# A change to a kernel

A Trainium2 kernel in Tile. Each change is traced through the code before it is run; then its result is given, and at the end why.

## The inputs

From the reference program:

~~~python
D_MODEL = 1024
BATCH = 1
SEQ = 1024
DEPTH = 2
N_MIXERS = 2
N_ATTN_LAYERS = (DEPTH + 1) // 2
N_POOL_LAYERS = DEPTH // 2
N_HEADS = 8
HEAD_DIM = D_MODEL // (2 * N_HEADS)
V_DIM = 2 * HEAD_DIM
QK_WIDTH = 2 * N_HEADS * HEAD_DIM
ROT_DIM = HEAD_DIM // 4
ROPE_THETA = 500000.0
Q_BLOCK = 128
SUBLN_EPS = 1e-5
POOL_WINDOWS = (2, 4, 8, 16)
N_POOL_GROUPS = len(POOL_WINDOWS)
POOL_GROUP_DIM = D_MODEL // N_POOL_GROUPS
N_GROUPS = 4
EXPERTS_PER_GROUP = 8
N_EXPERTS = N_GROUPS * EXPERTS_PER_GROUP
TOP_K = 2
D_EXPERT = D_MODEL // 2
MOE_BLOCK = 128
ROUTER_BIAS_SCALE = 0.01
DEEPNORM_ALPHA = (2 * DEPTH) ** 0.25
DEEPNORM_BETA = (8 * DEPTH) ** -0.25
LN_EPS = 1e-5
CHUNK = 64
EPS = 1e-6
ROPE_THETA_2 = 10000.0
RET_HEADS = 4
RET_HEAD_DIM = 64
RET_WIDTH = RET_HEADS * RET_HEAD_DIM
MLA_HEADS = 8
MLA_NOPE = 64
MLA_ROPE = 32
MLA_V = 64
MLA_WIDTH = MLA_HEADS * MLA_V
MLA_Q_RANK = 256
MLA_KV_RANK = 128
GLA_HEADS = 4
GLA_DK = 32
GLA_DV = 64
GLA_KWIDTH = GLA_HEADS * GLA_DK
def setup_inputs(seed=0):
    out = dict(first_inputs(seed))
    for name, value in second_inputs(seed + 1).items():
        if name != "x":
            out[name + "_2"] = value
    return out
def setup_inputs(seed=0):
    import zlib
    import numpy as np
    out = dict(_drawn_inputs(seed))
    spreads = {}
    factors = {'attn_lk1': 3.566,
     'attn_lq2': 4.2,
     'attn_sub_g': 4.379,
     'pool_scale': 6.112,
     'moe_b_grp_router': 6.973,
     'moe_b_exp_router': 5.045,
     'norm_w_2': 6.9,
     'ada_b_2': 2.87,
     'mla_q_norm_2': 8.0,
     'w_uq_2': 2.723,
     'mla_kv_norm_2': 8.0,
     'gla_b_g2_2': 8.0,
     'gla_norm_2': 8.0,
     'final_norm_2': 2.874}
    for name, (base, spread) in spreads.items():
        noise = np.random.default_rng([zlib.crc32(name.encode()), seed]).standard_normal(out[name].shape)
        drawn = base * np.exp(spread * noise) if base else spread * noise
        out[name] = jnp.asarray(drawn.astype(out[name].dtype))
    for name, factor in factors.items():
        out[name] = (out[name] * factor).astype(out[name].dtype)
    return out
~~~

## The kernel

This version passes the check below. Parts that the changes do not touch are left out, as marked.

~~~python
import math
from contextlib import ExitStack
import numpy as np
import concourse.bass as bass
import concourse.tile as tile
from concourse import mybir
from concourse.bass import ds
F32 = mybir.dt.float32
F32R = mybir.dt.float32r
BF16 = mybir.dt.bfloat16
I32 = mybir.dt.int32
AF = mybir.ActivationFunctionType
ALU = mybir.AluOpType
AX = mybir.AxisListType
PSUM = bass.MemoryType.PSUM
S = 1024
D = 1024
P = 128
NT = S // P
KD = D // P
NH = 8
# ... lines 22 to 53 left out
    same = ch[:, None] == ch[None, :]
# ... lines 55 to 57 left out
class Ctx:
# ... lines 59 to 61 left out
    def name(self, s):
        self.n += 1
        return f"{s}_{self.n}"
    def split(self, src, hi, lo, hi_eng="act"):
        nc = self.nc
        if hi_eng == "act":
            nc.scalar.activation(hi, src, AF.Copy)
        elif hi_eng == "dve":
            nc.vector.tensor_copy(hi, src)
        else:
            nc.gpsimd.tensor_copy(hi, src)
        (nc.gpsimd if hi_eng == "pool" else nc.vector).tensor_tensor(lo, src, hi.bitcast(F32), op=ALU.subtract)
# ... lines 74 to 78 left out
    def transpose_split(self, src, hi, lo, ps, scale=None):
        nc = self.nc
        for g in range(2):
            tp = ps.tile([P, 4, P], F32, tag="tp", name=self.name("tp"))
# ... lines 83 to 85 left out
    def load_raw(self, view, pool, tag):
        raw = pool.tile([P, 2048], F32, tag=tag, name=self.name("wraw"))
        a, b = view.shape[1:]
        raw = raw.rearrange("p (a b) -> p a b", b=b)
        self.nc.sync.dma_start(raw, view)
        return raw
    def split_w(self, raw, pool, tag, lo_eng=None):
        a, b = raw.shape[1:]
        w = pool.tile([P, 2, a, b], F32R, tag=tag, name=self.name("wcut"))
        hi, lo = w[:, 0], w[:, 1]
        self.nc.scalar.activation(hi, raw, AF.Copy)
        (lo_eng or self.nc.vector).tensor_tensor(lo, raw, hi.bitcast(F32), op=ALU.subtract)
# ... lines 98 to 102 left out
class Weights:
    def __init__(self, g, slots, cut):
        self.g, self.cut = g, cut
        self.use(slots)
    def use(self, slots, turn=0):
        self.slots, self.turn = slots, turn
    def load(self, view):
        raw = self.g.load_raw(view, *self.slots[self.turn % len(self.slots)])
        self.turn += 1
        return raw
    def split(self, raw, lo_eng=None):
        return self.g.split_w(raw, *self.cut, lo_eng)
def phase_qkv(g, x_in, v_sb, fill):
# ... lines 116 to 118 left out
    with tc.tile_pool(name="p1", bufs=1) as p1, tc.tile_pool(name="p1w", bufs=2) as pw, \
         tc.tile_pool(name="p1ps", bufs=2, space=PSUM) as ps:
# ... lines 121 to 131 left out
        for b in range(4):
            for wi, dst in ((0, qd), (1, kd)):
                c0 = wi * D + b * 256
                raw, first = piece(c0) if first is None else first, None
# ... lines 136 to 175 left out
            raw = piece(c0)
# ... lines 177 to 184 left out
class Attention:
# ... lines 186 to 212 left out
    def spare(self):
# ... lines 214 to 216 left out
    def load(self, h):
        g, nc, a = self.g, self.g.nc, self.g.a
        qk = self.qk[h] = []
        for m in range(2):
            r = 2 * h + m
            q, kh, kl = (self.pk[h % 2].tile([P, S], F32R, tag=f"{n}{m}", name=g.name(n)) for n in ("q", "kh", "kl"))
            nc.sync.dma_start(q.bitcast(F32), a["qd"][r].rearrange("s d t -> (s d) t"))
            for half in range(2):
                nc.sync.dma_start(kh[64 * half:64 * half + 64].bitcast(F32), a["kd"][r, 0])
                nc.sync.dma_start(kl[64 * half:64 * half + 64].bitcast(F32), a["kd"][r, 1])
            qk.append((q, kh, kl))
    def tile(self):
        return self.PS.tile([P, S], F32, tag="S", name=self.g.name("S"))
    def scores(self, h, i):
        g, nc, B = self.g, self.g.nc, self.g.nc.vector
# ... lines 232 to 263 left out
        B.scalar_tensor_tensor(f, sm[0], self.nlam, f, op0=ALU.mult, op1=ALU.mult)
# ... lines 265 to 314 left out
    def turn_out(self, h):
        nc, o = self.g.nc, self.oraw.pop(h)
        tp = self.tile()
# ... lines 318 to 320 left out
    def run(self, oT, fill):
        g, tc = self.g, self.g.tc
        self.oT = oT
        with tc.tile_pool(name="p2k", bufs=1) as pk, tc.tile_pool(name="p2c", bufs=1) as pc, tc.tile_pool(name="p2p", bufs=2) as self.pp, \
             tc.tile_pool(name="p2ps", bufs=4, space=PSUM) as self.PS:
            self.pk.append(pk)
            self.lambdas(pc)
            self.last = pc.tile([P, NT], F32, name="osq_last")
            st = {}
            order = (("long", 0, 0), ("long", 1, 1), ("short", 2, 2), ("short", 0, 0), ("long", 2, 1), ("short", 1, 1))
            for n in range(4 * NH + 2):
                for kind, step, lag in order:
                    u = n - lag
                    if not 0 <= u < 4 * NH:
                        continue
                    h, k = divmod(u, 4)
                    i = k if kind == "short" else 7 - k
                    if step == 0:
                        if kind == "long" and k == 0:
                            if h + 1 < NH:
                                self.load(h + 1)
                            self.oraw[h] = self.pp.tile([P, NT, P], F32, tag="oraw", name=g.name("oraw"))
                            self.s0[h] = self.pp.tile([P, NT], F32, tag="s0", name=g.name("s0"), bufs=3)
                            fill(h)
                        st[kind, u] = self.scores(h, i)
                    elif step == 1:
                        st[kind, u] = self.turn(st[kind, u], i)
                    else:
                        self.out(st.pop((kind, u)), h, i)
                        if kind == "short" and k == 3:
                            self.norm(h)
                if n % 4 == 3 and n >= 7:
                    self.turn_out(n // 4 - 1)
            self.turn_out(NH - 1)
ALPHA = 4.0 ** 0.25
def layer_norm(g, pool, z, dst, gb, eps=1e-5):
# ... lines 357 to 369 left out
def spread_norm(g, pool, z, gb, eps=1e-5):
# ... lines 371 to 384 left out
def load_gb(g, pool, tag, layer, n):
    gb = pool.tile([P, 2, D], F32, tag=tag, name=g.name("gb"))
    for j, a in enumerate((g.a["ln_g"], g.a["ln_b"])):
        g.nc.sync.dma_start(gb[:, j], a[layer, n:n + 1].broadcast_to([P, D]))
    return gb
class Moe:
    def __init__(self, g, layer, wp, pool, h, hd, yd):
        self.g, self.l, self.wp, self.rt, self.h, self.hd, self.yd = g, layer, wp, pool, h, hd, yd
# ... lines 393 to 400 left out
        wg, wu, wd = (a[n][layer] for n in ("moe_w_gate", "moe_w_up", "moe_w_down"))
        rows = lambda w, kb: w[kb * 512:kb * 512 + 512].rearrange("(k p) c -> p k c", p=P)
        cols = lambda w, n: w[:, n * 512:n * 512 + 512].rearrange("(k p) c -> p k c", p=P)
        self.views, self.raws = [], []
# ... lines 405 to 410 left out
        for _ in range(n):
# ... lines 412 to 416 left out
    def turn(self, t, ps, pool):
# ... lines 418 to 420 left out
        for q in range(2):
            tp = ps.tile([P, 4, P], F32, tag="tp", name=g.name("tp"))
# ... lines 423 to 429 left out
        lp = ps.tile([P, 512], F32, tag="tp", name=g.name("lp"))
# ... lines 431 to 436 left out
    def temp(self, pool, lead, T, trail, n, dt=F32):
        lead, trail = tuple(lead), tuple(trail)
# ... lines 439 to 441 left out
        return x[:, 0:math.prod(shape)].rearrange(f"p ({' '.join(names)}) -> p {' '.join(names)}", **dict(zip(names, shape)))
# ... lines 443 to 453 left out
    def route(self, t0, t1, pool, ps):
        g, nc = self.g, self.g.nc
        T, B = t1 - t0, nc.vector
        ts = slice(t0, t1)
        lg = self.lg[:, ts]
        if t0 == 0:
# ... lines 460 to 463 left out
            self.idx = pool.tile([P, 2, 32], I32, name=g.name("idx"))
            self.sg = pool.tile([P, 32], F32, name=g.name("sg"))
            self.sums(ps, "tb", bufs=2)
# ... lines 467 to 490 left out
        if t1 == NT:
            self.slots()
# ... lines 493 to 496 left out
        B.tensor_reduce(gp, gx, axis=AX.X, op=ALU.add)
# ... lines 498 to 502 left out
        B.tensor_scalar(dp, dl, 1.0, None, op0=ALU.add)
# ... lines 504 to 507 left out
        if t1 == NT:
# ... lines 509 to 518 left out
            self.nround = pool.tile([P, 1], I32, name=g.name("nround"))
            B.tensor_copy(self.nround, rn)
    def sums(self, ps, tag, **kw):
        self.tb, self.tg = (ps.tile([P, n, 32], F32, tag=tag, name=self.g.name("tb"), **kw) for n in (2, 1))
    def windows(self, pool, t0, t1):
        g, B, T, ts = self.g, self.g.nc.vector, t1 - t0, slice(t0, t1)
# ... lines 525 to 532 left out
        self.sum(self.tb, A, Bm[:, :, :, 0:2], t0, t1)
# ... lines 534 to 543 left out
    def slots(self):
        self.g.nc.vector.tensor_scalar(self.idx, self.tb, 2.0 * S, None, op0=ALU.add)
    def slot_gates(self):
        self.g.nc.vector.tensor_copy(self.sg, self.tg[:, 0])
    def gather(self, xg, idx):
        self.g.nc.gpsimd.indirect_dma_start(out=xg, out_offset=None, in_=self.hd,
            in_offset=bass.IndirectOffsetOnAxis(ap=idx, axis=0), bounds_check=S - 1, oob_is_err=False)
    def x_t(self, xg, pool, ps):
        g = self.g
        xh = pool.tile([P, KD, P], F32R, tag="xgh", name=g.name("xgh"))
        xl = pool.tile([P, KD, P], F32R, tag="xgl", name=g.name("xgl"))
        g.transpose_split(xg.rearrange("p (k d) -> p k d", d=P), xh, xl, ps)
        return xh, xl
    def gate_up(self, wg, wu, x, pool, ps, lo_eng=None):
        g, nc = self.g, self.g.nc
        acc = [ps.tile([P, 512], F32, tag=f"acc{j}", name=g.name("gu")) for j in range(2)]
        for kb in range(2):
            for j, w in enumerate((wg, wu)):
                if w is None:
                    wh, wl = self.next_w(lo_eng)
                else:
                    wh, wl = self.wp.split(self.wp.load(w[kb * 512:kb * 512 + 512].rearrange("(k p) c -> p k c", p=P)))
                for k in range(4):
                    kk = 4 * kb + k
                    g.mm3(acc[j], x[0][:, kk], x[1][:, kk], wh[:, k], wl[:, k], kk == 0, kk == KD - 1)
# ... lines 569 to 572 left out
    def down(self, wd, sg, gate, yidx, pool, ps, no_dep):
# ... lines 574 to 576 left out
        tp = ps.tile([P, 4, P], F32, tag="tp", name=g.name("tp"))
        sv = sg.rearrange("p (k d) -> p k d", d=P)
        for k in range(4):
            nc.tensor.transpose(tp[:, k], sv[:, k], g.ident)
        g.split(tp, hh, hl)
        y = pool.tile([P, D], F32, tag="yo", name=g.name("yo"))
        for n in range(2):
            if wd is None:
                wh, wl = self.next_w()
            else:
                wh, wl = self.wp.split(self.wp.load(wd[:, n * 512:n * 512 + 512].rearrange("(k p) c -> p k c", p=P)))
# ... lines 588 to 590 left out
            if n == 0:
                nc.scalar.activation(y[:, 0:512], acc, AF.Copy, scale=gate)
            else:
                nc.vector.tensor_scalar(y[:, 512:1024], acc, gate, None, op0=ALU.mult)
        st = nc.gpsimd.indirect_dma_start(out=self.yd, out_offset=bass.IndirectOffsetOnAxis(ap=yidx, axis=0), in_=y, in_offset=None,
                                          bounds_check=2 * S - 1, oob_is_err=False)
        if no_dep is not None:
# ... lines 598 to 604 stand in the diff
        with tc.tile_pool(name=g.name("moex"), bufs=1, **near) as xp, tc.tile_pool(name=g.name("moe"), bufs=2, **near) as pool, \
             tc.tile_pool(name=g.name("moeps"), bufs=2, space=PSUM, **near) as ps:
            xgs = [xp.tile([P, D], F32, name=g.name("xg")) for _ in range(2)]
            for x in xgs:
                nc.gpsimd.memset(x, 0.0)
            no_dep = []
            self.gather(xgs[0], self.idx[:, 0, 0:1])
            self.gather(xgs[1], self.idx[:, 0, 1:2])
            pend = None
# ... lines 614 to 621 stand in the diff
                    x = self.x_t(xgs[(e + 1) % len(xgs)], pool, ps)
                if pend is not None:
                    pe, psg = pend
# ... lines 625 to 630 stand in the diff
                self.sums(ps, "tp")
                for t0 in (0, 4):
                    self.gates(self.windows(self.rt, t0, t0 + 4), t0, t0 + 4)
                self.slots()
                self.slot_gates()
                with tc.For_i(0, 32, 1) as e:
                    ic = pool.tile([P, 2, 1], I32, tag="ic", name=g.name("ic"))
                    nc.vector.tensor_copy(ic, self.idx[:, :, ds(e, 1)])
                    gc = pool.tile([P, 1], F32, tag="gc", name=g.name("gc"))
                    nc.vector.tensor_copy(gc, self.sg[:, ds(e, 1)])
                    self.gather(xgs[0], ic[:, 0])
                    x = self.x_t(xgs[0], pool, ps)
                    one = lambda w: w[ds(e, 1)].rearrange("o r c -> (o r) c")
                    sg = self.gate_up(one(wg), one(wu), x, pool, ps)
                    self.down(one(wd), sg, gc, ic[:, 1], pool, ps, None)
    def combine(self, t, y, pool, gb):
        g, nc, z = self.g, self.g.nc, self.h[t]
        nc.sync.dma_start(y, self.yd.rearrange("(k t p) d -> t p k d", k=2, p=P)[t])
        nc.gpsimd.tensor_tensor(y[:, 0], y[:, 0], y[:, 1], op=ALU.add)
        nc.vector.scalar_tensor_tensor(z, z, ALPHA, y[:, 0], op0=ALU.mult, op1=ALU.add)
        spread_norm(g, pool, z, gb)
        return z
def consts(g, pool, tmp):
# ... lines 654 to 658 left out
    tri = tmp.tile([P, P], F32, name="tri_f")
# ... lines 660 to 667 left out
    nc.vector.tensor_scalar(g.rounds, g.iota[:, 0:8], 128.0, 128.0, op0=ALU.mult, op1=ALU.add)
    g.tcode = pool.tile([P, 2, NT, 2], F32, name="tcode")
    nc.sync.dma_start(g.tcode, a["tcode"])
    g.mhalf = pool.tile([P, 8], F32, name="mhalf")
    nc.vector.memset(g.mhalf, -0.5)
    g.mone = pool.tile([P, 8], F32, name="mone")
    nc.vector.memset(g.mone, -1.0)
# ... lines 675 to 681 stand in the diff
    with tc.tile_pool(name=g.name("pl"), **near) as pool, tc.tile_pool(name=g.name("plps"), space=PSUM, **near) as ps:
        def cut(t):
            ah, al = (pool.tile([P, KD, P], F32R, tag=tag, name=g.name(tag)) for tag in ("ah", "al"))
            n = KD // len(act)
            for ks in firsts if t == 0 else (order,):
                for j in range(len(act)):
                    k = [x for x in ks if x // n == j]
                    if k:
                        k0, k1 = min(k), max(k) + 1
                        g.split(act[j][:, k0 - j * n:k1 - j * n, t * P:t * P + P], ah[:, k0:k1], al[:, k0:k1])
            return ah, al
        def mm(acc, a, n, ks):
            for k in ks:
                wh, wl = W[2 * n + k // 4]
                g.mm3(acc, a[0][:, k], a[1][:, k], wh[:, k % 4], wl[:, k % 4], k == order[0], k == order[-1])
        a = cut(0)
        for t in range(NT):
            z = h[t]
            acc = [ps.tile([P, 512], F32, tag=f"acc{n}", name=g.name("acc"), bufs=1) for n in range(2)]
            nxt = cut(t + 1) if t + 1 < NT else None
            if t == NT - 2:
                released()
            if t == 0:
                for ks in firsts:
                    for n in range(2):
                        mm(acc[n], a, n, ks)
            for n in range(2):
                if t > 0:
                    mm(acc[n], a, n, order)
                    if n == 0:
                        hT = moe.turn(t - 1, ps, pool)
                    else:
                        moe.logits(t - 1, hT, ps)
                zn = z[:, n * 512:n * 512 + 512]
# ... lines 716 to 721 stand in the diff
        g.mm3(acc, wh[:, k, col:col + P], wl[:, k, col:col + P], xh[:, k], xl[:, k], k == 0, k == nk - 1)
class Pooling:
# ... lines 724 to 737 stand in the diff
        g = self.g
        acc = ps.tile([P, 512], F32, tag="acc", name=g.name("acc"))
        t_gemm(g, *w, m * P, *x[half], acc)
        g.nc.scalar.activation(self.chunk(gi, m)[:, half * 512:half * 512 + 512], acc, AF.Copy)
    def features(self, gi, m, pool):
        g, nc = self.g, self.g.nc
        w, u = 2 << gi, self.chunk(gi, m)
# ... lines 745 to 751 left out
        nc.vector.tensor_mul(first[:, :w], cur[:, :w], self.mavg[:, gi, :w])
# ... lines 753 to 755 left out
    def group(self, gi, ps):
        g, nc = self.g, self.g.nc
        ph, pl = (self.R.tile([P, 2, S], F32R, tag=tag, name=g.name("ph")) for tag in ("r6", "r7"))
        for m in range(2):
            g.split(self.chunk(gi, m), ph[:, m], pl[:, m])
        gh, gl = (x[:, 2 * gi:2 * gi + 2] for x in self.wg)
        for m in range(2):
            for half in range(2):
                acc = ps.tile([P, 512], F32, tag="acc", name=g.name("acc"))
                sl = slice(half * 512, half * 512 + 512)
                t_gemm(g, gh, gl, m * P, ph[:, :, sl], pl[:, :, sl], acc, 2)
# ... lines 767 to 772 stand in the diff
        nc.sync.dma_start(self.ls, a["pool_scale"].rearrange("o (k p) -> p (o k)", p=P))
        self.y = [self.H.tile([P, 4, S], F32, tag="wcut", name=g.name("yT")) for _ in range(2)]
        for half in range(2):
            for j in range(2):
                for m in range(2):
# ... lines 778 to 793 stand in the diff
        for j in (2, 3):
            self.group(self.order[j], ps)
def mod_rows(g, layer, blk, pool, buf, state):
    nc, a = g.nc, g.a
    if "c" not in state:
        c = pool.tile([P, KD], F32, tag="c", name="c_raw", bufs=1)
        nc.sync.dma_start(c, a["c_2"].rearrange("o (k p) -> p (o k)", p=P))
        ce = pool.tile([P, KD], F32, tag="ce", name="c_exp", bufs=1)
# ... lines 802 to 821 left out
def mod_store(g, md, pool, ps, state):
# ... lines 823 to 825 left out
    layer, sl, s = state.pop("sum")
    acc = ps.tile([P, 512], F32, tag="tp", name=g.name("mod"))
    nc.tensor.matmul(acc[0:1], state["one"], s, start=True, stop=True)
    b = pool.tile([1, 512], F32, tag="adab", name=g.name("adab"), bufs=1)
    nc.sync.dma_start(b, g.a["ada_b_2"][layer:layer + 1, sl])
    nc.vector.tensor_add(b, acc[0:1], b)
# ... lines 832 to 856 stand in the diff
        B.tensor_scalar(cs[:, 0], cs[:, 0], -2.0, 1.0, op0=ALU.mult, op1=ALU.add)
        B.tensor_scalar(cs[:, 1], cs[:, 1], cst[:, 2 + j:3 + j], None, op0=ALU.mult)
        nc.sync.dma_start(rd[j, :, :, sl].rearrange("a p t -> p a t"), cs)
class Second:
    def __init__(self, g, H, R, md, zd, mixd, rd, qrd, xnext):
        self.g, self.H, self.R = g, H, R
        self.md, self.zd, self.mixd, self.rd, self.qrd, self.xnext = md, zd, mixd, rd, qrd, xnext
    def pool(self, name, bufs, **kw):
        return self.g.tc.tile_pool(name=self.g.name(name), bufs=bufs, reuse_waits="tile", **kw)
    def h(self, shape, dtype=F32):
# ... lines 867 to 881 stand in the diff
        nc.scalar.activation(junk, x, AF.Square, accum_out=ss)
        nc.vector.tensor_scalar(ss, ss, 1.0 / D, 1e-6, op0=ALU.mult, op1=ALU.add)
        return g.rsqrt(pool, ss, [P, 1])
    def take_input(self, t, x, pool, hn=None):
        g, nc = self.g, self.g.nc
        hn = pool.tile([P, D], F32, tag="hn", name=g.name("hn")) if hn is None else hn
        rs = self.rms(x, hn, pool)
        nc.vector.scalar_tensor_tensor(hn, x, rs, self.mod[:, 0], op0=ALU.mult, op1=ALU.mult)
        nc.gpsimd.tensor_tensor(hn, hn, self.mod[:, 1], op=ALU.add)
        return hn
    def turn_input(self, t, hn, tp=None):
        g, nc = self.g, self.g.nc
        if tp is None:
            tp = self.PS.tile([P, S], F32, tag="tp", name=g.name("tp"))
        tp = tp.rearrange("p (k t) -> p k t", t=P)
        for k in range(KD):
            nc.tensor.transpose(tp[:, k], hn[:, k * P:k * P + P], g.ident)
        g.split(tp, *(x[:, :, t % 4 * P:t % 4 * P + P] for x in self.x2[t // 4]))
    def piece(self, c0):
        g, nc = self.g, self.g.nc
        raw = self.W.tile([P, KD, P], F32, tag="wraw", name=g.name("wraw"))
        if c0 is None:
            self.low_load(raw)
        else:
            nc.sync.dma_start(raw, g.a["w_in_2"][self.l][:, c0:c0 + P].rearrange("(k p) c -> p k c", p=P))
        wh = self.W.tile([P, KD, P], F32R, tag="whi", name=g.name("whi"))
        wl = self.W.tile([P, KD, P], F32R, tag="wlo", name=g.name("wlo"))
        g.split(raw, wh, wl)
        return wh, wl
    def next_piece(self):
        w = self.ahead
        self.todo = self.todo[1:]
        self.ahead = self.piece(self.todo[0]) if self.todo else None
        return w
    def tcol(self):
        wh, wl = self.next_piece()
        acc = self.ps("A")
        for half in range(2):
            t_gemm(self.g, wh, wl, 0, *self.x2[half], acc[:, half * 512:half * 512 + 512])
# ... lines 921 to 923 left out
    def natural(self, dst):
# ... lines 925 to 927 left out
        tp = self.ps("B").rearrange("p (t c) -> p t c", c=P)
        for t in range(NT):
            nc.tensor.transpose(tp[:, t], v[:, t * P:t * P + P], g.ident)
        nc.vector.tensor_copy(dst, tp)
    def first_tile(self):
        wh, wl = self.next_piece()
        acc = self.ps("A")
        for half in range(2):
            t_gemm(self.g, wh, wl, 0, *self.x2[half], acc[:, half * 512:half * 512 + 512])
            if half == 0:
                self.turn_input(NT - 1, self.last, self.ps("B"))
        return acc
    def rope64(self, acc, dst):
        g, B = self.g, self.g.nc.vector
        f, u = self.t4("ta"), self.t4("tb")
# ... lines 943 to 947 left out
    def low_load(self, raw):
        g, nc = self.g, self.g.nc
        nc.gpsimd.memset(raw, 0.0)
        wv = g.a["w_in_2"][self.l].rearrange("(k p) c -> p k c", p=P)
        for dc, sc, n in ((0, 2464, 16), (64, 1408, 32), (96, 1424, 16), (112, 1408, 16)):
            nc.sync.dma_start(raw[:, :, dc:dc + n], wv[:, :, sc:sc + n])
# ... lines 954 to 957 left out
    def store_mix(self, v, z, chunk):
        g, nc = self.g, self.g.nc
        nc.vector.tensor_mul(z, v, z)
        hi, lo = self.t4("tb"), self.t4("lo")
        g.split(z, hi.bitcast(F32R), lo.bitcast(F32R))
        nc.sync.dma_start(self.mixd[0, chunk * P:chunk * P + P], hi)
        nc.sync.dma_start(self.mixd[1, chunk * P:chunk * P + P], lo)
    def head_norm(self, mix, gain):
        g, nc = self.g, self.g.nc
        sq = [self.t4(tag) for tag in ("tb", "lo")]
        for c in range(2):
            nc.scalar.activation(sq[c], mix[:, c], AF.Square)
            ss = self.ps("B")
            for half in range(2):
                sl = slice(half * 512, half * 512 + 512)
# ... lines 973 to 976 left out
        for c in range(2):
            if gain is None:
# ... lines 979 to 983 left out
        B, G = nc.vector, nc.gpsimd
# ... lines 985 to 995 left out
            ps = self.ps("B")
# ... lines 997 to 1026 left out
        B = nc.vector
# ... lines 1028 to 1033 left out
        lp = self.ps("B")
# ... lines 1035 to 1039 left out
        B.tensor_scalar(la, lp, 0.0, None, op0=ALU.min)
# ... lines 1041 to 1043 left out
        cp = self.ps("B")
# ... lines 1045 to 1057 left out
        B.scalar_tensor_tensor(kl, gk, ks, kl, op0=ALU.mult, op1=ALU.mult)
        B.scalar_tensor_tensor(ken, gk, ks, en, op0=ALU.mult, op1=ALU.mult)
        B.scalar_tensor_tensor(kep, gk, ks, ep, op0=ALU.mult, op1=ALU.mult)
# ... lines 1061 to 1063 left out
        B, G = nc.vector, nc.gpsimd
# ... lines 1065 to 1075 left out
            ps1, ps2 = self.ps("B"), self.ps("B")
# ... lines 1077 to 1183 left out
        ss = self.ps("B")
# ... lines 1185 to 1197 left out
        r = self.ps("B")
        for half in range(2):
# ... lines 1200 to 1203 left out
    def mla(self, late, early):
        g, nc, a, l = self.g, self.g.nc, self.g.a, self.l
        B = nc.vector
# ... lines 1207 to 1212 left out
        for k in range(2):
            raw = early.tile([P, 8, 96], F32, tag="uw", name=g.name("uq"))
# ... lines 1215 to 1231 left out
        acc_tile = lambda: self.PS.tile([P, S], F32, tag="S", name=g.name("S"))
# ... lines 1233 to 1239 left out
        for grp in range(2):
# ... lines 1241 to 1245 left out
            nc.sync.dma_start(self.qrd[0, grp], hi)
            nc.sync.dma_start(self.qrd[1, grp], u)
# ... lines 1248 to 1252 left out
        g.split(self.lowcum[64:96, 0], kr[0], kr[1])
# ... lines 1254 to 1256 left out
        def heads(pair):
# ... lines 1258 to 1260 left out
            for half in range(2):
                sl = slice(half * 512, half * 512 + 512)
                w2 = lambda w: w[:, 2 * pair:2 * pair + 2].rearrange("p h d -> p (h d)")
                g.mm3(acc[:, sl], w2(wk[0]), w2(wk[1]), kvlat[:, 0, sl], kvlat[:, 1, sl], True, True)
            for q in range(2):
                g.split(acc[64 * q:64 * q + 64], ks[q][0:64, 0], ks[q][0:64, 1])
            acc = qgemm(wq, pair * P)
            for q in range(2):
# ... lines 1269 to 1272 left out
                for j in range(2):
                    nc.sync.dma_start(qs[q][64:96, j].bitcast(F32), self.qrd[j, h // 4, 32 * (h % 4):32 * (h % 4) + 32])
# ... lines 1275 to 1283 left out
        on = {}
        todo = []
        for pair in range(4):
            for j in range(16):
                i = j // 2 % 4 if j % 2 else 7 - j // 2 % 4
                todo.append((2 * pair + (j + j // 8) % 2, i))
        st = {}
        for n in range(len(todo) + 4):
            if n < len(todo):
                h, i = todo[n]
                if n % 16 == 0:
                    on[h // 2] = late.tile([P, S], F32, tag="on", name=g.name("on"))
                ks, qs = sets[h // 2]
                st[n] = self.attend_scores(qs[h % 2], ks[h % 2], i, early, late)
            if n >= 4:
                h, i = todo[n - 4]
                self.attend_out(st.pop(n - 4), i, h, v_sb, on[h // 2])
                if (n - 4) % 16 == 15:
                    pair = h // 2
                    z = t4("z")
                    nc.sync.dma_start(z, self.zd[pair * P:pair * P + P])
# ... lines 1305 to 1309 left out
            if n % 16 == 3 and n < 64:
                self.load_out(n // 16, late)
    def attend_scores(self, qs, ks, i, pool, late):
        g, nc = self.g, self.g.nc
        B = nc.vector
        n = (i + 1) * P
        small = i < 4
        s = (self.PSs if small else self.PS).tile([P, 512 if small else S], F32, tag="S", name=g.name("S"))
# ... lines 1318 to 1329 left out
        p = late.tile([P, 512], F32, tag="ps", name=g.name("ps"), bufs=2) if small else self.t4("p")
# ... lines 1331 to 1333 left out
        return [s, p, late]
# ... lines 1335 to 1347 left out
    def attend_out(self, st, i, h, v_sb, on):
        nc = self.g.nc
        s, pT, _ = st
# ... lines 1351 to 1355 left out
    def load_out(self, piece, pool):
# ... lines 1357 to 1361 left out
        for q in range(2):
            raw = pool.tile([P, 2, 512], F32, tag="z", name=g.name("wo"), bufs=1)
            r0 = kb * 512 + q * 256
            nc.sync.dma_start(raw, a["w_out_2"][l][r0:r0 + 256, n * 512:n * 512 + 512].rearrange("(k p) c -> p k c", p=P))
            g.split(raw, hi[:, 2 * q:2 * q + 2], lo[:, 2 * q:2 * q + 2], "pool")
        self.wo.append((hi, lo))
    def load_mix(self, t, pool):
        g, nc = self.g, self.g.nc
        m = pool.tile([P, 2, KD, P], F32R, tag="mx", name=g.name("mx"))
        for a0, a1 in ((0, 5), (6, 8), (5, 6)) if t < 2 else ((0, 8),):
            for j in range(2):
                nc.sync.dma_start(m[:, j, a0:a1].bitcast(F32), self.mixd[j, a0 * P:a1 * P, t * P:t * P + P].rearrange("(k p) t -> p k t", p=P))
        return m
    def output(self, t, x, m, gt, d):
        g, nc = self.g, self.g.nc
        acc = self.PS.tile([P, S], F32, tag="acc", name=g.name("acc"))
        order = (0, 1, 2, 3, 4, 6, 7, 5)
        for n in range(2):
            for k in order:
# ... lines 1381 to 1384 left out
    def weights(self):
        self.wes = ExitStack()
        self.W = self.wes.enter_context(self.pool("W2", 2))
    def layer(self, l, xres, finish):
# ... lines 1389 to 1392 left out
        with self.pool("mla", 1) as late, self.pool("mle", 1) as early, self.pool("mlps", 2, space=PSUM) as self.PSs, self.pool("mlpb", 3, space=PSUM) as self.PS:
            self.mla(late, early)
        self.weights()
        with self.pool("ox", 2) as pool, self.pool("om", 2) as pm, self.pool("oc", 1) as pc, self.pool("oxps", 2, space=PSUM) as self.PS:
            hn = [pool.tile([P, D], F32, tag="hn", name=g.name("hn"))]
            x = pool.tile([P, D], F32, tag="x", name=g.name("x"))
            ms = [self.load_mix(t, pm) for t in range(2)]
            gt = pc.tile([P, D], F32, tag="gt", name=g.name("gt"))
            for t in range(NT):
                if t > 0:
                    hn.append(pool.tile([P, D], F32, tag="hn", name=g.name("hn")))
                    x = pool.tile([P, D], F32, tag="x", name=g.name("x"))
                if t > 1:
                    ms.append(self.load_mix(t, pm))
                nc.sync.dma_start(x, xres[t * P:t * P + P])
# ... lines 1408 to 1414 stand in the diff
                    continue
                nc.sync.dma_start(self.xnext[t * P:t * P + P], x)
                self.take_input(t, x, pool, hn[t])
                if t > 0:
                    self.turn_input(t - 1, hn[t - 1])
            self.last = hn[NT - 1]
def b2_consts(g, pool, tmp):
    nc, a = g.nc, g.a
    def load(name, shape):
        t = pool.tile(shape, F32, name="c_" + name)
        nc.sync.dma_start(t, a[name])
        return t
    g.r_dm = load("r_dm", [P, 4, P])
    g.r_kw = load("r_kw", [P, 4])
    g.r_qw = load("r_qw", [P, 2, P])
    g.r_sd = load("r_sd", [P, 2])
    g.bones = load("bones", [P, P])
    g.tri16 = load("tri16", [P, P])
    g.gmask = load("gmask", [P, 2, P])
# ... lines 1434 to 1438 left out
    qm = tmp.tile([P, P], F32, name="qm_f")
# ... lines 1440 to 1445 left out
INPUTS = ["x", "attn_w_qkv", "attn_w_o", "attn_lq1", "attn_lk1", "attn_lq2", "attn_lk2", "attn_sub_g", "pool_w_in",
          "pool_w_grp", "pool_scale", "pool_w_out", "ln_g", "ln_b", "moe_w_grp_router", "moe_b_grp_router",
# ... lines 1448 to 1450 left out
def program(tc, a, out):
    nc = tc.nc
    g = Ctx(tc, a)
    dram = lambda name, shape: nc.dram_tensor(name, shape, F32).ap()
    a["qd"], a["kd"] = dram("qd", (16, 2, 64, S)), dram("kd", (16, 2, 64, S))
    hd, h2d, yd = dram("hd", (S, D)), dram("h2d", (S, D)), dram("yd", (2 * S, D))
    hd1, yd1 = dram("hd1", (S, D)), dram("yd1", (2 * S, D))
    md, zd, mixd, rd = dram("md", (2, 3 * D)), dram("zd", (512, S)), dram("mixd", (2, D, S)), dram("rd", (2, 2, P, S))
    qrd = dram("qrd", (2, 2, P, S))
    x1d, x2d = dram("x1d", (S, D)), dram("x2d", (S, D))
    x_in, out = a["x"][0], out[0]
    lam_init = 0.8 - 0.6 * math.exp(0.0)
    pool_of = lambda name, **kw: tc.tile_pool(name=g.name(name), bufs=1, **kw)
    rows = lambda ap, t: ap[t * P:t * P + P]
    with pool_of("const") as cp, ExitStack() as r2:
        with pool_of("tmp") as tmp:
            consts(g, cp, tmp)
        near = lambda name, bufs, **kw: tc.tile_pool(name=g.name(name), bufs=bufs, reuse_waits="tile", **kw)
        right, st = ExitStack(), ExitStack()
        with pool_of("pk0") as pk, pool_of("v") as vp:
            v_sb = vp.tile([P, NT, D], F32, name="v_sb")
# ... lines 1472 to 1474 left out
            def fill(j, pool, ps):
                for x in blocks[j]:
                    mod_store(g, md, pool, ps, state)
                    mod_rows(g, x // 6, x % 6, pool, at.spare, state)
                if j == 10:
                    mod_store(g, md, pool, ps, state)
                elif j == 11:
                    at.load(0)
            phase_qkv(g, x_in, v_sb, fill)
            oT = right.enter_context(near("o", 1, side="right")).tile([P, NH, S], F32, name="oT")
            ex = ExitStack()
            ep, raws = ex.enter_context(near("ex", 4, side="right")), []
            at.run(oT, lambda h: raws.append(g.load_raw(proj_piece(a["attn_w_o"][0], h - 4), ep, "w")) if h >= 4 else None)
        H, R = r2.enter_context(near("H", 4)), r2.enter_context(near("R", 1))
        cut, slots = (H, "wcut"), [(R, f"r{j}") for j in range(4, 8)]
        W = [g.split_w(raw, *cut) for raw in raws]
        ex.close()
        hs = [R.tile([P, 2, D], F32, tag=f"r{j}", name=f"h{j}") for j in range(4)]
# ... lines 1493 to 1495 left out
        wp = Weights(g, slots[:3], cut)
        with near("rt", 1) as rt:
            moe = Moe(g, 0, wp, rt, h, hd, yd)
            gb = load_gb(g, R, "r7", 0, 0)
            moe.prefetch(3)
            def released():
# ... lines 1502 to 1523 stand in the diff
                def out_piece(pool, tag):
                    W.append(g.split_w(wp.load(proj_piece(a["pool_w_out"][0], len(W))), pool, tag))
                pooling.run(x2, pool, ps, lambda: out_piece(*cut))
            w1 = ExitStack()
            wx = w1.enter_context(near("wo", 2, side="right"))
            out_piece(wx, "w")
            out_piece(wx, "w")
            out_piece(*cut)
        wp.use(slots[:3])
        with near("rt1", 1) as rt:
            moe1 = Moe(g, 1, wp, rt, h, hd1, yd1)
            gb = load_gb(g, R, "r7", 1, 0)
            moe1.prefetch(3)
# ... lines 1537 to 1555 stand in the diff
                    L.turn_input(t, hn)
            L.last = hn
        def finish(t, x, y, pool):
            if t == 0:
                L.fn = pool.tile([P, D], F32, tag="fn", name="fn", bufs=1)
                nc.sync.dma_start(L.fn, a["final_norm_2"][None, :].broadcast_to([P, D]))
            rs = L.rms(x, y, pool)
            nc.vector.scalar_tensor_tensor(y, x, rs, L.fn, op0=ALU.mult, op1=ALU.mult)
            nc.sync.dma_start(rows(out, t), y)
        L.layer(0, x1d, None)
        L.layer(1, x2d, finish)
        L.wes.close()
def kernel(**inputs):
# ... lines 1569 to 1579 left out
    out = nc.dram_tensor("out_0_dram", (1, S, D), F32, kind="ExternalOutput").ap()
# ... lines 1581 to 1584 left out
~~~

## The check

Each version is built for the chip and then run in the instruction-level simulator with its race detector on. The run must end, and the outputs must be finite and agree with the reference within bounds. A version can fail by a data race, a semaphore race, a deadlock, NaN or inf, wrong values, a read of memory that it has not written, or a refusal by the build. The simulator fills memory that was never written with NaN and refuses most reads of bytes that still belong to an earlier tile. Tile gives a tile its slot at its first write; tiles of one tag take their slots in the order in which the code first writes them, while other ready work may be reordered; a deadlock over slots is found when the kernel is built.

## Change 1, to the kernel above

~~~diff
--- before.py
+++ after.py
@@ -598,7 +598,7 @@
             for o in no_dep:
                 g.tc.declare_no_dep(st.ins, o.ins, reason="other rows")
             no_dep.append(st)
-    def run(self, fill=None):
+    def run(self, spare, ahead):
         g, nc, tc, a, l = self.g, self.g.nc, self.g.tc, self.g.a, self.l
         wg, wu, wd = a["moe_w_gate"][l], a["moe_w_up"][l], a["moe_w_down"][l]
         near = dict(reuse_waits="tile")
@@ -614,8 +614,6 @@
             x = self.x_t(xgs[0], pool, ps)
             for e in range(32):
                 sg = self.gate_up(None, None, x, pool, ps, None if e else nc.gpsimd)
-                if fill is not None:
-                    fill(e, xp)
                 if e + 2 < 32:
                     self.gather(xgs[(e + 2) % len(xgs)], self.idx[:, 0, e + 2:e + 3])
                 if e + 1 < 32:
@@ -625,6 +623,8 @@
                     self.down(None, psg, self.sg[:, pe:pe + 1], self.idx[:, 1, pe:pe + 1], pool, ps, no_dep)
                 pend = (e, sg)
             self.down(None, pend[1], self.sg[:, 31:32], self.idx[:, 1, 31:32], pool, ps, no_dep)
+            ahead()
+            self.wp.use(spare)
             nr = nc.values_load(self.nround[0:1, 0:1], min_val=0, max_val=7, skip_runtime_bounds_check_because="a count of comparisons")
             with tc.For_i(0, nr, 1):
                 nc.vector.tensor_scalar(self.pos, self.pos, -float(P), None, op0=ALU.add)
@@ -675,7 +675,7 @@
 def proj_piece(w, j):
     n, kb = divmod(j, 2)
     return w[kb * 512:kb * 512 + 512, n * 512:n * 512 + 512].rearrange("(k p) c -> p k c", p=P)
-def proj_ln(g, W, act, order, late, h, gb, moe, released):
+def proj_ln(g, W, act, order, late, h, gb, moe, released, fill=None):
     nc, tc = g.nc, g.tc
     near = dict(bufs=2, reuse_waits="tile")
     firsts = (order[:-late], order[-late:])
@@ -716,6 +716,8 @@
                 nc.vector.scalar_tensor_tensor(zn, zn, ALPHA, acc[n], op0=ALU.mult, op1=ALU.add)
             layer_norm(g, pool, z, z, gb)
             a = nxt
+            if fill is not None:
+                fill(t, pool)
         moe.logits(NT - 1, moe.turn(NT - 1, ps, pool), ps)
 def t_gemm(g, wh, wl, col, xh, xl, acc, nk=KD):
     for k in range(nk):
@@ -724,14 +726,12 @@
     order = (3, 2, 1, 0)
     def __init__(self, g, wp, H, R):
         self.g, self.wp, self.H, self.R = g, wp, H, R
-        self.raws = [self.load(gi) for gi in self.order[:2]]
     def load(self, gi):
         a = self.g.a
         return self.wp.load(a["pool_w_grp"][0].rearrange("g (c p) d -> p (g c) d", p=P) if gi is None else
                             a["pool_w_in"][0][:, gi * 256:gi * 256 + 256].rearrange("(k p) c -> p k c", p=P))
     def start(self):
-        self.ws = [self.wp.split(self.raws.pop(0)) for _ in range(2)]
-        self.raws += [self.load(self.order[2]), self.load(None)]
+        self.ws = [self.wp.split(self.load(gi)) for gi in self.order[:2]]
     def chunk(self, gi, m):
         return self.y[gi // 2][:, 2 * (gi % 2) + m]
     def gemm(self, gi, m, half, w, x, ps):
@@ -767,6 +767,7 @@
                 nc.scalar.activation(self.chunk(gi, m)[:, sl], acc, AF.Copy, scale=self.ls[:, 2 * gi + m:2 * gi + m + 1])
     def run(self, x, pool, ps, after):
         g, nc, a = self.g, self.g.nc, self.g.a
+        raws = [self.load(self.order[2]), self.load(None)]
         self.mavg = pool.tile([P, 4, 16], F32, name="mavg")
         nc.sync.dma_start(self.mavg, a["mavg"])
         self.ls = pool.tile([P, KD], F32, name="ls")
@@ -778,16 +779,15 @@
                     self.gemm(self.order[j], m, half, self.ws[j], x, ps)
                     if half == 1:
                         self.features(self.order[j], m, pool)
-        w = self.wp.split(self.raws.pop(0))
-        self.wg = self.wp.split(self.raws.pop(0))
-        self.raws.append(self.load(self.order[3]))
+        w, self.wg = (self.wp.split(raw) for raw in raws)
+        raw = self.load(self.order[3])
         for j in (2, 3):
             for m in range(2):
                 for half in range(2):
                     self.gemm(self.order[j], m, half, w, x, ps)
                 self.features(self.order[j], m, pool)
             if j == 2:
-                w = self.wp.split(self.raws.pop(0))
+                w = self.wp.split(raw)
             else:
                 after()
             self.group(self.order[j - 2], ps)
@@ -832,25 +832,25 @@
     nc.sync.dma_start(md[layer:layer + 1, sl], b)
 def rope_tables(g, pool, rd, part):
     nc, a = g.nc, g.a
-    B, n = nc.vector, S // 16
-    cst = pool.tile([P, 4], F32, tag="rc_c", name=g.name("ropec"))
+    B, n = nc.vector, S // 4
+    cst = pool.tile([P, 4], F32, tag="rc_c", name=g.name("ropec"), bufs=1)
     nc.sync.dma_start(cst[:, 0:2], a["inv"])
     nc.sync.dma_start(cst[:, 2:4], a["rsgn"])
     sl = slice(part * n, part * n + n)
-    pi = pool.tile([P, n], I32, tag="rc_i", name=g.name("posi"))
+    pi = pool.tile([P, n], I32, tag="rc_i", name=g.name("posi"), bufs=1)
     nc.sync.dma_start(pi, a["positions_2"][:, sl].broadcast_to([P, n]))
-    pf = pool.tile([P, n], F32, tag="rc_f", name=g.name("posf"))
+    pf = pool.tile([P, n], F32, tag="rc_f", name=g.name("posf"), bufs=1)
     B.tensor_copy(pf, pi)
     for j in range(2):
-        an = pool.tile([P, n], F32, tag="rc_a", name=g.name("an"))
+        an = pool.tile([P, n], F32, tag="rc_a", name=g.name("an"), bufs=1)
         B.tensor_scalar(an, pf, cst[:, j:j + 1], None, op0=ALU.mult)
-        q = pool.tile([P, n], F32, tag="rc_n", name=g.name("nn"))
+        q = pool.tile([P, n], F32, tag="rc_n", name=g.name("nn"), bufs=1)
         B.tensor_scalar(q, an, 1.0 / (2 * math.pi), 12582912.0, op0=ALU.mult, op1=ALU.add)
         B.tensor_scalar(q, q, 12582912.0, None, op0=ALU.subtract)
         for cc in (6.28125, 4059.0 / 2 ** 21, 2 * math.pi - 6.28125 - 4059.0 / 2 ** 21):
             B.scalar_tensor_tensor(an, q, -cc, an, op0=ALU.mult, op1=ALU.add)
         B.tensor_scalar(an, an, 3.1415925, -3.1415925, op0=ALU.min, op1=ALU.max)
-        cs = pool.tile([P, 2, n], F32, tag="rc_o", name=g.name("cs"))
+        cs = pool.tile([P, 2, n], F32, tag="rc_o", name=g.name("cs"), bufs=1)
         nc.scalar.activation(cs[:, 1], an, AF.Sin)
         nc.scalar.activation(cs[:, 0], an, AF.Sin, scale=0.5)
         B.tensor_mul(cs[:, 0], cs[:, 0], cs[:, 0])
@@ -867,15 +867,16 @@
         return self.H.tile(shape, dtype, tag="wcut", name=self.g.name("h"))
     def r(self, j, shape, dtype=F32):
         return self.R.tile(shape, dtype, tag=f"r{j}", name=self.g.name("r"))
-    def start_layer(self, l, pool, tmp=None):
-        g, nc = self.g, self.g.nc
-        self.x2 = [[self.h([P, KD, 512], F32R) for part in range(2)] for half in range(2)]
-        self.mod = pool.tile([P, 2, D], F32, tag="mod", name=g.name("mod"), bufs=1)
-        nw = (tmp or pool).tile([P, D], F32, tag="hn", name=g.name("nw"))
+    def load_mod(self, l, pool, tag, tmp, ttag):
+        g, nc = self.g, self.g.nc
+        self.mod = pool.tile([P, 2, D], F32, tag=tag, name=g.name("mod"))
+        nw = tmp.tile([P, D], F32, tag=ttag, name=g.name("nw"))
         nc.sync.dma_start(self.mod[:, 0], self.md[l:l + 1, D:2 * D].broadcast_to([P, D]))
         nc.sync.dma_start(self.mod[:, 1], self.md[l:l + 1, 0:D].broadcast_to([P, D]))
         nc.sync.dma_start(nw, g.a["norm_w_2"][l:l + 1].broadcast_to([P, D]))
         nc.vector.scalar_tensor_tensor(self.mod[:, 0], self.mod[:, 0], 1.0, nw, op0=ALU.add, op1=ALU.mult)
+    def start_layer(self):
+        self.x2 = [[self.h([P, KD, 512], F32R) for part in range(2)] for half in range(2)]
     def rms(self, x, junk, pool):
         g, nc = self.g, self.g.nc
         ss = pool.tile([P, 1], F32, tag="ss", name=g.name("ss"))
@@ -1408,7 +1409,8 @@
                 if t == 0:
                     nc.sync.dma_start(gt, self.md[l:l + 1, 2 * D:3 * D].broadcast_to([P, D]))
                     if finish is None:
-                        self.start_layer(l + 1, pc, pool)
+                        self.load_mod(l + 1, pc, "mod", pool, "hn")
+                        self.start_layer()
                 self.output(t, x, ms[t], gt, hn[t])
                 if finish is not None:
                     finish(t, x, hn[t], pool)
@@ -1502,22 +1504,29 @@
                 right.close()
                 wp.use(slots[:3] + [(right.enter_context(near("wx", 1, side="right")), "w")] + slots[3:], 3)
                 moe.prefetch(1)
-            proj_ln(g, W, [oT], tuple(range(8)), 1, h, gb, moe, released)
-            moe.run(lambda e, pool: rope_tables(g, pool, rd, e // 2) if e % 2 == 0 else None)
+            proj_ln(g, W, [oT], tuple(range(8)), 1, h, gb, moe, released, lambda t, pool: rope_tables(g, pool, rd, t) if t < 4 else None)
+            pooling = Pooling(g, wp, H, R)
+            def ahead():
+                wp.use(slots[:2])
+                pooling.start()
+                gbs.append(load_gb(g, R, "r6", 0, 1))
+            gbs = []
+            moe.run([wp.slots[3], slots[3]], ahead)
             right.close()
         wp.use(slots[:2])
-        pooling = Pooling(g, wp, H, R)
         with near("pm", 2) as pool, near("pmps", 4, space=PSUM) as ps:
             with near("hT", 1, side="right") as tp:
                 x2 = [[tp.tile([P, KD, 512], F32R, name=f"pool_{half}{part}") for part in range(2)] for half in range(2)]
                 with near("cb0ps", 2, space=PSUM) as tps:
-                    gb = load_gb(g, R, "r6", 0, 1)
                     for t in range(NT):
-                        if t % 4 == 0:
-                            ys = [H.tile([P, 2, 2, D], F32, tag="wcut", name=g.name("y")) for _ in range(2)]
-                        if t == 4:
-                            pooling.start()
-                        z = moe.combine(t, ys[t // 2 % 2][:, t % 2], pool, gb)
+                        if t == 0:
+                            y = R.tile([P, 2, D], F32, tag="r7", name=g.name("y"))
+                        elif t % 2 == 1:
+                            yy = H.tile([P, 2, 2, D], F32, tag="wcut", name=g.name("y"))
+                            y = yy[:, 0]
+                        else:
+                            y = yy[:, 1]
+                        z = moe.combine(t, y, pool, gbs[0])
                         sl = slice(t % 4 * P, t % 4 * P + P)
                         g.transpose_split(z.rearrange("p (k d) -> p k d", d=P), *(x[:, :, sl] for x in x2[t // 4]), tps)
                 W = []
@@ -1537,19 +1546,18 @@
             order = tuple(2 * gi + m for gi in pooling.order for m in range(2))
             proj_ln(g, W, pooling.y, order, 2, h, gb, moe1, lambda: None)
             w1.close()
-            with near("wx1", 1, side="right") as wx:
+            with near("wx1", 1) as wx:
                 wp.use(slots[:3] + [(wx, "w")] + slots[3:], 3)
-                moe1.run()
+                gbs, L = [], Second(g, H, R, md, zd, mixd, rd, qrd, x2d)
+                moe1.run([(wx, "w"), slots[0]], lambda: (gbs.append(load_gb(g, R, "r6", 1, 1)), L.load_mod(0, R, "r7", R, "r5")))
         cp2 = r2.enter_context(pool_of("const2", side="right"))
         with pool_of("tmp2", side="right") as tmp:
             b2_consts(g, cp2, tmp)
-        L = Second(g, H, R, md, zd, mixd, rd, qrd, x2d)
         L.weights()
         with L.pool("cb1", 2) as pool, L.pool("cb1ps", 2, space=PSUM) as L.PS:
-            gb = load_gb(g, R, "r6", 1, 1)
-            L.start_layer(0, pool)
+            L.start_layer()
             for t in range(NT):
-                x = moe1.combine(t, R.tile([P, 2, D], F32, tag=("r4", "r5", "r7")[t % 3], name=g.name("y")), pool, gb)
+                x = moe1.combine(t, R.tile([P, 2, D], F32, tag=("r4", "r5")[t % 2], name=g.name("y")), pool, gbs[0])
                 nc.sync.dma_start(rows(x1d, t), x)
                 hn = L.take_input(t, x, pool)
                 if t < NT - 1:
~~~

### Trace

1. The hunks, in order.
 - `Moe.run` takes `spare, ahead`. The per-expert `fill` goes. After the last `down`, `ahead()` and `self.wp.use(spare)` run before `values_load`.
 - `proj_ln` gains `fill(t, pool)` after `layer_norm`.
 - `Pooling`: the loads in `__init__` go. `start` loads and splits two pieces, and `run` loads the next two.
 - `rope_tables`: `n` goes from 64 to 256 and the `rc_*` tags get `bufs=1`.
 - `start_layer` is divided into `load_mod` (mod and nw tiles) and `start_layer` (four `wcut` tiles).
 - Program, first MoE: rope goes to `proj_ln`, `ahead` fills r4, r5 and r6, and combine's `y` sits in r7 and then in `wcut` tiles.
 - Program, second MoE: `wx1` moves to the left side, `gbs` to r6, mod to r7, nw to r5, and combine's y to r4/r5.

2. Names and arguments. Is `gbs` bound before `ahead` runs? `gbs = []` stands before `moe.run(...)`, and `ahead` is called inside it. What is `wp.slots[3]` at that call? `released()` ran at t = 6 of `proj_ln` and set r4, r5, r6, wx, r7. So the list is wx and r7, taken before `ahead` changes `wp.slots`. In the second MoE the list is wx1 and r4, and `L` is bound on the line above. The old `L = Second(...)` is removed and no use precedes the new one.

3. Rope coverage. Parts t = 0..3 with n = 256 cover columns 0-255, 256-511, 512-767 and 768-1023 of `rd`. That is the whole of S = 1024, which the old 16 parts of 64 also covered. `cs` is [P, 2, 256] and goes to `rd[j, :, :, sl]` rearranged to p, a, t, so the shapes agree. All 1024 columns are issued before the first MoE, well ahead of any reader in `Second`.

4. Can `bufs=1` lock up? For j = 0, `an` is written, then `q`, then `cs`, and the store leaves. For j = 1, `an` needs the j = 0 `an` released, whose last readers are the two Sin activations. Those wait only on earlier work. `cs` of j = 1 waits for the j = 0 store. `cst`, `pi` and `pf` of part 1 wait for part 0's last reads. Each wait points backwards in program order, so there is no cycle.

5. Space of the rope tiles in `pl`. Per partition: rc_i, rc_f, rc_a and rc_n are 1024 bytes each, rc_o is 2048, and rc_c is small. That is 6144 bytes plus one padded scrap. At that moment H is 4 × 16 KiB = 64 KiB, R is 8 × 8 KiB = 64 KiB, oT is 32 KiB and ah/al are 2 × 2 × 4 KiB = 16 KiB, so 176 KiB is known. The constants, `rt`, `layer_norm` and `moe.turn` tiles are in left-out lines. The Trainium skill's SBUF page gives about 208 KiB usable on trn2. The total cannot be formed, so this stays an open risk and not a finding.

6. `ahead` in the first MoE. `wp.use(slots[:2])` sends the two `pooling.start` loads to r4 and r5. Each is split into a `wcut` tile, and `load_gb` takes r6. Earlier raws in these tags were read by `split_w` during the expert loop or the last `down`, and the new tiles come later in tag order. Do the raws block anything? r4 and r5 are released after their splits. The two `ws` tiles hold 2 of the 4 `wcut` slots.

7. The overflow loop with that holding. Each trip of `gate_up` loads to wx, then r7, alternately, splits to `wcut`, and runs four `mm3` calls. Only one cut tile is needed at a time, and two are free. `down` is the same with n = 0, 1. No loop tile lands in r4, r5 or r6, so `ws` and the r6 tile are not disturbed over any number of rounds. With zero rounds the pre-loop writes stand alone just the same.

8. Combine, first MoE. t = 0 uses r7 with [P, 2, D], 8 KiB. t = 1 creates `yy` and takes half 0, t = 2 takes half 1. t = 3, 5 and 7 create new ones; t = 7 uses half 0 only. Each `yy` is 2·2·1024·4 = 16 KiB, which equals a `wcut` slot. Two slots rotate: the tile of t = 5 waits for t = 1/2 to end. Does any read touch unwritten bytes? `combine` writes the whole `y` by DMA and reads the same `y`. Half 1 of the t = 7 tile is never read.

9. `Pooling.run`. After `wp.use(slots[:2])` the turn is 0: order[2] goes to r4, the group weights to r5. Then `self.y` takes two `wcut` slots as the `yy` tiles end: ws 2 + y 2 = 4. `w` and `self.wg` need the two `ws` slots, free once the j = 0, 1 gemms end, and these come first. `raw` goes to r4 after the order[2] raw was split. At j = 2 the new `w` waits for the old `w`, whose gemms are already issued. `group` takes r6 and r7; the gb and the t = 0 `y` are done by then. No wait runs forward.

10. Second MoE. `moe1` reads through r4, r5, r6, wx1, r7, as its `use(..., 3)` sets. `ahead` puts gb in r6, mod (8 KiB) in r7 and nw (4 KiB) in r5, all within the tags' 8 KiB. `md` was written in the `phase_qkv` stage by `mod_store`, so the read has a writer. The loop then uses wx1 and r4. Do y tiles overwrite mod? `("r4", "r5")[t % 2]` avoids r6 and r7. r5 for t = 1 waits for nw's one reader. mod is last read by `take_input` at t = 7, and later uses of r7 in `layer` come after that in code.

11. `start_layer` in `layer`. `load_mod(l + 1, pc, "mod", pool, "hn")` keeps mod in `pc`, whose default is 1 buffer, and nw in the two-slot `hn` tag. nw's first write precedes hn[0]'s, and nw is released after one instruction. `self.start_layer()` follows with four `wcut` tiles, still before `take_input` and the turns. Nothing reads `x2` in between.

12. `wx1` on the left. It opens after `pl` closed and inside `rt1`; the MoE pools open above it and close first, so the stack order holds. Then `const2` opens on the right, where `w1` has been closed. The size of 8 KiB is unchanged.

13. Operands and engines. No added line gives GpSimd or a DMA a PSUM operand. Sin on ScalarE and the VectorE ops keep their forms, with a larger free size of 256. Tile's own semaphores cover the moved loads.

14. Forecast. No certain fault is found. The riskiest new access is `ws`, r6 and r7 living across the dynamic loop; `self.wp.use(spare)` closes it, as the loop's loads touch other tags. The remaining doubt is the 6 KiB of rope tiles beside oT, where a build refusal for space would show first. A pass is expected.

Verdict before the run: it passes the check (chance of passing: 80 in 100).

### Result

The version deadlocked.

~~~text
DeadlockException: Deadlock detected!
Tile wraw_2094_11804 (needed by I-11805, InstDMACopy from kernel.py::90) is waiting for a slot of tag 'r4' of pool 'R_939' (bufs=1); all of that tag's slots are held by wraw_2062_11518.
Tile wraw_2120_12093 (needed by I-12094, InstDMACopy from kernel.py::90) is waiting for a slot of tag 'r5' of pool 'R_939' (bufs=1); all of that tag's slots are held by wraw_2063_11520.
Tile wcut_1979_11123 (needed by I-11021, BassTileLoopBlock from kernel.py::629) is waiting for a slot of tag 'wcut' of pool 'H_938' (bufs=4); only 2 of that tag's slots are held (by wcut_1960_11003, wcut_1962_11008), but this control-flow block can't start until as many are free as its body uses.
If the tiles on a line above must be live at the same time, raise bufs= for their tag or give some of them another tag.
  line 1589, in kernel: with tile.TileContext(nc) as tc:
~~~

## Trying a fix

The third message line is the root: the loop block at line 629 needs `wcut` slots for its body, and `wcut_1960_11003` and `wcut_1962_11008` hold two of four. They are the `ws` tiles that `pooling.start()` splits inside `ahead`, read only by gemms after the loop. Each inner trip makes six cut tiles, and the block reserves its slots before it starts, so step 7's two free slots do not suffice. The `r4` and `r5` lines follow: `wraw_2062_11518` and `wraw_2063_11520`, loaded by `Pooling.run`, await splits behind the stalled block. A repair must keep `wcut` empty across the loop. Keeping the raw loads early in r4 and r5, which this loop never uses, and splitting afterwards preserves the prefetch. The second `ahead` holds no `wcut` tile.

~~~diff
--- before.py
+++ after.py
@@ -731,6 +731,8 @@
         return self.wp.load(a["pool_w_grp"][0].rearrange("g (c p) d -> p (g c) d", p=P) if gi is None else
                             a["pool_w_in"][0][:, gi * 256:gi * 256 + 256].rearrange("(k p) c -> p k c", p=P))
+    def ahead(self):
+        self.raws = [self.load(gi) for gi in self.order[:2]]
     def start(self):
-        self.ws = [self.wp.split(self.load(gi)) for gi in self.order[:2]]
+        self.ws = [self.wp.split(raw) for raw in self.raws]
     def chunk(self, gi, m):
         return self.y[gi // 2][:, 2 * (gi % 2) + m]
@@ -1509,5 +1511,5 @@
             def ahead():
                 wp.use(slots[:2])
-                pooling.start()
+                pooling.ahead()
                 gbs.append(load_gb(g, R, "r6", 0, 1))
             gbs = []
@@ -1515,4 +1517,5 @@
             right.close()
         wp.use(slots[:2])
+        pooling.start()
         with near("pm", 2) as pool, near("pmps", 4, space=PSUM) as ps:
             with near("hT", 1, side="right") as tp:
~~~

The `ws` tiles now follow the loop's cut tiles in tag order, so all four `wcut` slots can drain before the block starts. The raws hold r4 and r5 across it, while its loads use wx and r7. Afterwards `ws` takes two slots and the combine's `yy` tiles rotate through the other two. No tile grows. Remaining doubts are the 6 KiB of rope tiles in step 5 and a fault that the deadlock hid in the second MoE. A pass is likely. Chance of passing: 85 in 100.

The patched version passed the check.

The run confirms that splitting `ws` after the loop removes the deadlock, and that rope tiles and second MoE pass too; nothing ran on a chip. The patch cures the fault for the check. It gives up the early splits; both raw loads stay ahead of the loop. "A repair must keep `wcut` empty across the loop" is too strong: the message also offers "another tag", so separate cut slots for the loop would also break the circle, if SBUF has room for them.

## Why change 1 failed

The rule comes from the message: a control-flow block "can't start until as many are free as its body uses". The body's cut tiles outnumber the tag's slots, so a tile of that tag held over the block, and released only by code that itself waits for the block, closes a circle. Before the change `pooling.start()` ran at t = 4 of combine, so `ws` was not live across the loop.

On a chip. The build stops while the instructions are being ordered, so no program exists and nothing reaches a chip.

The trace in hindsight. Step 7 went wrong: "Only one cut tile is needed at a time, and two are free." It judged the loop tile by tile, as unrolled code, and assumed slots inside a `For_i` are claimed one at a time. Step 6 had counted the two held slots correctly. Asking where `ws` is last read, together with how many `wcut` slots the block claims at its start, would have exposed the conflict.

Step 14 repeated the error: `self.wp.use(spare)` changes only the raw slots. `Weights.cut` stays `(H, "wcut")`, the tag holding `ws`. Step 9's "No wait runs forward" missed that its waits depend on a loop that itself waits for `Pooling.run`.

Step 5's open space doubt is no fault: the patched version keeps the rope tiles there and built.

To carry over. When a change makes tiles live across a control-flow block such as a `For_i`, count every slot of a tag that the block's body uses against those still free at its start, since the block claims them as a unit. Check the cut tag as well as the raw tags.
